# A change to a kernel

A Trainium2 kernel in Tile. Each change is traced through the code before it is run; then its result is given, and at the end why.

## The inputs

From the reference program:

~~~python
D_MODEL = 1024
BATCH = 1
SEQ = 512
DEPTH = 1
GRID_W = 64
DILATED_GROUPS = ((128, 1), (512, 4), (2048, 16))
N_GROUPS_A = len(DILATED_GROUPS)
HEADS_PER_GROUP_A = 8
HEAD_DIM_A = 64
N_HEADS_A = N_GROUPS_A * HEADS_PER_GROUP_A
GROUP_WIDTH_A = HEADS_PER_GROUP_A * HEAD_DIM_A
A_QKV_WIDTH = 3 * N_HEADS_A * HEAD_DIM_A
BAND_BLK = 64
N_HEADS_B = 8
N_KV_B = 2
GQA_GROUP_B = N_HEADS_B // N_KV_B
HEAD_DIM_B = 128
B_Q_WIDTH = N_HEADS_B * HEAD_DIM_B
B_KV_WIDTH = N_KV_B * HEAD_DIM_B
ROPE_THETA = 10000.0
Q_BLOCK = 128
N_BRANCHES = 2
GATE_WIDTH = N_BRANCHES * D_MODEL
IN_WIDTH = A_QKV_WIDTH + B_Q_WIDTH + 2 * B_KV_WIDTH + GATE_WIDTH
N_BUCKETS = 32
MAX_DISTANCE = 1024
D_FF = 2816
EPS = 1e-6
NEG_INF = -1e30
kernel_name = 'hybrid_dilated_axial_gqa_macaron'
_drawn_inputs = setup_inputs
def setup_inputs(seed: int = 0) -> dict:
    key = jax.random.key(seed)
    ks = jax.random.split(key, 24)
    f32 = jnp.float32
    def w(k, shape, fan_in):
        return jax.random.normal(k, shape, f32) * (fan_in ** -0.5)
    def gain(k, shape):
        return 1.0 + 0.05 * jax.random.normal(k, shape, f32)
    L, D = DEPTH, D_MODEL
    return {
        'x': jax.random.normal(ks[0], (BATCH, SEQ, D), f32),
        'ffn1_norm': gain(ks[1], (L, D)),
        'ffn1_w1': w(ks[2], (L, D, D_FF), D),
        'ffn1_w3': w(ks[3], (L, D, D_FF), D),
        'ffn1_w2': w(ks[4], (L, D_FF, D), D_FF),
        'mix_norm': gain(ks[5], (L, D)),
        'w_in': w(ks[6], (L, D, IN_WIDTH), D),
        'b_gate': 0.02 * jax.random.normal(ks[7], (L, GATE_WIDTH), f32),
        'q_norm': gain(ks[8], (L, HEAD_DIM_B)),
        'k_norm': gain(ks[9], (L, HEAD_DIM_B)),
        'rel_bias': 0.5 * jax.random.normal(ks[10], (N_BUCKETS, N_HEADS_A), f32),
        'w_branch_a': w(ks[11], (L, GROUP_WIDTH_A, D), GROUP_WIDTH_A),
        'w_branch_b': w(ks[12], (L, B_Q_WIDTH, D), B_Q_WIDTH),
        'w_out': w(ks[13], (L, D, D), D),
        'ffn2_norm': gain(ks[14], (L, D)),
        'ffn2_w1': w(ks[15], (L, D, D_FF), D),
        'ffn2_w3': w(ks[16], (L, D, D_FF), D),
        'ffn2_w2': w(ks[17], (L, D_FF, D), D_FF),
        'final_norm': gain(ks[18], (D,)),
    }
def setup_inputs(seed=0):
    import zlib
    import numpy as np
    out = dict(_drawn_inputs(seed))
    spreads = {}
    factors = {'mix_norm': 7.809, 'b_gate': 8.0, 'q_norm': 8.0, 'k_norm': 8.0, 'ffn2_norm': 2.898}
    for name, (base, spread) in spreads.items():
        noise = np.random.default_rng([zlib.crc32(name.encode()), seed]).standard_normal(out[name].shape)
        drawn = base * np.exp(spread * noise) if base else spread * noise
        out[name] = __import__('jax').numpy.asarray(drawn.astype(out[name].dtype))
    for name, factor in factors.items():
        out[name] = (out[name] * factor).astype(out[name].dtype)
    return out
~~~

## The kernel

This version passes the check below.

~~~python
import math
from contextlib import ExitStack
import numpy as np
import concourse.bass as bass
import concourse.bacc as bacc
import concourse.tile as tile
from concourse import mybir
from concourse.bass_utils import run_bass_kernel_spmd
F32 = mybir.dt.float32
F32R = mybir.dt.float32r
AF = mybir.ActivationFunctionType
ALU = mybir.AluOpType
PSUM = bass.MemoryType.PSUM
DRAM = bass.MemoryType.DRAM
AHEAD = 2
GAP_X = 23
GAP_V = 4
GAP_S = 2
GAP_B = 1
LAG = 1
T = 512
D = 1024
NK = 8
FF = 2816
NF = 22
EPS = 1e-6
GRID_W = 64
N_BUCKETS = 32
MAX_DISTANCE = 1024
NEG = -1e30
V0, V1, V2 = 383, 255, 255
NV = V0 + V1 + V2
HD_A = 64
HD_B = 128
G_FFN1, G_MIX, G_FFN2, G_FIN, G_BG = 0, 8, 16, 24, 32
GP = 896
NP = GP + 1024
def tile_at(li):
    if li < 4:
        return 256 * li, (256 if li < 3 else 128), (0 if li < 3 else 64)
    return GP + 256 * (li - 4), 256, 256
def f32(t):
    return t.bitcast(F32)
class Layer:
    def __init__(self, ctx, tc, a):
        self.tc, self.nc, self.a = tc, tc.nc, a
        ctx.enter_context(tc.manual_schedule(engines={mybir.EngineType.PE}))
        pool = lambda n, **k: ctx.enter_context(tc.tile_pool(name=n, **k))
        self.dram = pool("dram", bufs=1, space=DRAM)
        self.cst = pool("cst", bufs=1)
        self.wp = pool("wp", bufs=3)
        self.tmp = pool("tmp", bufs=4)
        self.psm = pool("psm", bufs=4, space=PSUM)
        self.psa = pool("psa", bufs=4, space=PSUM)
        nc = self.nc
        c = self.cst
        self.x = [c.tile([128, T], F32, name=f"x{d}") for d in range(NK)]
        self.par = c.tile([128, 48], F32, name="par")
        nc.scalar.dma_start(self.par, a["par"])
        self.ident = c.tile([128, 128], F32, name="ident")
        self.ones = c.tile([128, 1], F32, name="ones")
        nc.vector.memset(self.ones, 1.0)
        self.mhalf = c.tile([128, 4], F32, name="mhalf")
        nc.vector.memset(self.mhalf, -0.5)
        nc.scalar.activation(self.ones, self.ones, AF.Copy)
        self.r = c.tile([128, 8], F32, name="r")
        self.R = c.tile([128, T], F32, name="R")
        self.acc = c.tile([128, T], F32, name="acc")
        self.open_h()
        self.gate_d = self.dram.tile([16, 128, T], F32, name="gate_d")
        self.items = ([("v", g) for g in range(3)] + [("qk", h) for h in range(4)] + [("g", j) for j in range(6)]
                      + [("b", 0), ("g", 6), ("g", 7), ("b", 1), ("b", 2)] + [("g", j) for j in range(8, 16)])
        span = {"v": ("wav", 4), "qk": ("waq", 6), "g": ("wg", 1), "b": ("wb", 4)}
        self.order = [("w13a", i) for i in range(2 * NF)] + [("w2a", i) for i in range(NF)]
        for kind, n in self.items:
            name, m = span[kind]
            self.order += [(name, m * n + i) for i in range(m)]
        self.order += [("wab", i) for i in range(12)] + [("wo", i) for i in range(8)]
        self.order += [("w13b", i) for i in range(2 * NF)] + [("w2b", i) for i in range(NF)]
        self.ready, self.used = [], 0
    def open_h(self):
        self.hctx = ExitStack()
        hp = self.hctx.enter_context(self.tc.tile_pool(name="hp", bufs=1, side="right", reuse_waits="tile"))
        self.hH = [hp.tile([128, T], F32R, name=f"hH{d}") for d in range(NK)]
        self.hL = [hp.tile([128, T], F32R, name=f"hL{d}") for d in range(NK)]
    def split(self, dst_pool, src, shape, tagH, tagL):
        nc = self.nc
        H = dst_pool.tile(shape, F32R, tag=tagH, name=tagH)
        L = dst_pool.tile(shape, F32R, tag=tagL, name=tagL)
        nc.scalar.copy(H, src)
        nc.vector.tensor_sub(L, src, f32(H))
        return H, L
    def prefetch(self):
        name, n = self.order[len(self.ready)]
        raw = self.wp.tile([128, 1024], F32, tag="wr", name="wr")
        self.nc.sync.dma_start(raw, self.a[name][n])
        self.ready.append(self.split(self.wp, raw, [128, 1024], "wh", "wl"))
    def weights(self, name, n):
        assert self.order[self.used] == (name, n), (self.order[self.used], name, n)
        while len(self.ready) < min(len(self.order), self.used + 1 + AHEAD):
            self.prefetch()
        self.used += 1
        return self.ready[self.used - 1]
    def mm3(self, out, lH, lL, rH, rL, start, stop):
        mm = self.nc.tensor.matmul
        mm(out, lH, rH, start=start, stop=False)
        mm(out, lH, rL, start=False, stop=False)
        mm(out, lL, rH, start=False, stop=stop)
    def bank(self):
        return self.psm.tile([128, T], F32, tag="mm", name="mm")
    def aux(self, name):
        return self.psa.tile([128, T], F32, tag="aux", name=name)
    def feat(self, name, n, done):
        ps = self.bank()
        H, L = self.weights(name, n)
        for k in range(NK):
            s = slice(128 * k, 128 * k + 128)
            self.mm3(ps, H[:, s], L[:, s], self.hH[k], self.hL[k], k == 0, k == NK - 1)
            if k == NK - 1:
                done(ps)
            yield
    def pair(self, name, done):
        ws = [self.weights(name, c) for c in range(2)]
        banks = [self.bank() for _ in ws]
        for k in range(NK):
            s = slice(128 * k, 128 * k + 128)
            for c, (H, L) in enumerate(ws):
                self.mm3(banks[c], H[:, s], L[:, s], self.hH[k], self.hL[k], k == 0, k == NK - 1)
                if k == NK - 1:
                    done[c](banks[c])
                yield
    def token(self, name, n, toks, done):
        banks = [self.bank() for _ in toks]
        for c in range(4):
            H, L = self.weights(name, n + c)
            for j, (b, tok) in enumerate(zip(banks, toks)):
                for kk in range(2):
                    k = 2 * c + kk
                    s = slice(512 * kk, 512 * kk + 512)
                    self.mm3(b, tok(self.hH[k]), tok(self.hL[k]), H[:, s], L[:, s], k == 0, k == NK - 1)
                    if k == NK - 1:
                        done(j, b)
                    yield
    def block(self, name, n):
        if n % 8 == 0:
            self.cur = self.weights(name, n // 8)
        s = slice(128 * (n % 8), 128 * (n % 8) + 128)
        return self.cur[0][:, s], self.cur[1][:, s]
    def blocks(self, name, rows):
        n = 0
        for pairs, done in rows:
            ps = self.bank()
            for k, pair in enumerate(pairs):
                self.mm3(ps, *self.block(name, n), *pair, k == 0, k == len(pairs) - 1)
                n += 1
            done(ps)
    @staticmethod
    def weave(main, fill):
        for n in main:
            for _ in range(n):
                next(fill, None)
    def norm_h(self, d, g):
        nc = self.nc
        gc = self.par[:, g + d:g + d + 1]
        nc.scalar.activation(self.hH[d], self.x[d], AF.Copy, scale=gc)
        nc.vector.scalar_tensor_tensor(self.hL[d], self.x[d], gc, f32(self.hH[d]), op0=ALU.mult, op1=ALU.subtract)
    def norm_sq(self, d):
        nc = self.nc
        if d == 0:
            nc.scalar.activation(self.acc, self.x[d], AF.Square)
        else:
            sq = self.tmp.tile([128, T], F32, tag="sq", name="sq", bufs=2)
            nc.scalar.activation(sq, self.x[d], AF.Square)
            eng = nc.vector if d >= NK - 2 else nc.gpsimd
            eng.tensor_add(self.acc, self.acc, sq)
    def rpow(self, dst, src, inv):
        nc = self.nc
        n = dst.shape[-1]
        ms = self.tmp.tile([128, 4], F32, tag="ms", name="ms")[:, :n]
        nc.vector.tensor_scalar(ms, src, inv, EPS, op0=ALU.mult, op1=ALU.add)
        nc.gpsimd.tensor_tensor(dst, ms, self.mhalf[:, :n], op=ALU.pow)
    def stat_r(self, parts=None, tiles=range(4)):
        ps = self.aux("stat")
        todo = [(src, i) for src in parts or [self.acc[:, :]] for i in tiles]
        for n, (src, i) in enumerate(todo):
            c = 128 * (i - tiles[0]) if src.shape[-1] < T else 128 * i
            self.nc.tensor.matmul(ps[:, i:i + 1], src[:, c:c + 128], self.ones, start=n == 0, stop=n == len(todo) - 1)
        s = slice(tiles[0], tiles[-1] + 1)
        self.rpow(self.r[:, s], ps[:, s], 1.0 / D)
    def stat_R(self, tiles=range(4)):
        nc = self.nc
        pr = self.aux("rb")
        for i in tiles:
            nc.tensor.transpose(pr[:, 128 * i:128 * i + 128], self.r[:, i:i + 1].to_broadcast([128, 128]), self.ident)
        s = slice(128 * tiles[0], 128 * tiles[-1] + 128)
        nc.scalar.copy(self.R[:, s], pr[:, s])
    def stat_p(self):
        nc = self.nc
        nc.vector.tensor_copy(self.Rp.rearrange("p (r m) -> p r m", r=4), self.R.rearrange("p (m r) -> p r m", r=4))
        pr = self.aux("rps")
        for r in range(4):
            nc.tensor.transpose(pr[:, r:r + 1], self.Rp[0:1, 128 * r:128 * r + 128], self.ident[0:1, 0:1])
        nc.vector.tensor_copy(self.r[:, 4:8], pr[:, 0:4])
    def ffn(self, s, gnext, hooks, out=None):
        nc, tc = self.nc, self.tc
        with tc.tile_pool(name="g", bufs=1, reuse_waits="tile") as gp:
            g, t = [], {}
            def done1(ps):
                t[1] = self.tmp.tile([128, T], F32, tag="t", name="t1")
                nc.vector.tensor_mul(t[1], ps, self.R)
                nc.scalar.activation(t[1], t[1], AF.Silu)
            def done3(ps):
                t3 = self.tmp.tile([128, T], F32, tag="t", name="t3")
                nc.vector.tensor_mul(t3, ps, self.R)
                self.pin = nc.gpsimd.tensor_mul(t3, t[1], t3)
                g.append(self.split(gp, t3, [128, T], f"gH{len(g)}", f"gL{len(g)}"))
            held = []
            def later(fn):
                return lambda ps: fn(ps) if held is None else held.append((fn, ps))
            def up():
                if s == "a":
                    yield from self.pair("w13a", (later(done1), later(done3)))
                for f in range(s == "a", NF):
                    yield from self.feat("w13" + s, 2 * f, later(done1))
                    yield from self.feat("w13" + s, 2 * f + 1, later(done3))
            def down(d, ps):
                nc.vector.scalar_tensor_tensor(self.x[d], ps, 0.5, self.x[d], op0=ALU.mult, op1=ALU.add)
                if out is None:
                    self.norm_h(d, gnext)
                    self.norm_sq(d)
                    return
                self.norm_sq(d)
                nc.scalar.activation(self.x[d], self.x[d], AF.Copy, scale=self.par[:, gnext + d:gnext + d + 1])
            for n, _ in enumerate(up()):
                if n in hooks:
                    hooks[n]()
                    if hooks[n] == self.stat_R:
                        for fn, ps in held:
                            fn(ps)
                        held = None
            rows = [(g, lambda ps, d=d: down(d, ps)) for d in range(NK)]
            if out is None:
                self.blocks("w2" + s, rows)
                return
            self.blocks("w2" + s, rows[:-1])
            d = NK - 1
            ws = [self.block("w2" + s, d * NF + f) for f in range(NF)]
            halves = []
            def tail(hf):
                cs = slice(256 * hf, 256 * hf + 256)
                tiles = range(2 * hf, 2 * hf + 2)
                self.stat_r([self.acc[:, :], halves[hf]], tiles)
                yield
                self.stat_R(tiles)
                for e in range(NK):
                    y = self.x[e][:, cs]
                    (nc.gpsimd if e in (1, 4) else nc.vector).tensor_mul(y, y, self.R[:, cs])
                    (nc.scalar if hf and e % 2 else nc.sync).dma_start(out[e][:, cs], y)
                yield
            first = None
            for hf in range(2):
                cs = slice(256 * hf, 256 * hf + 256)
                ps = self.bank()
                for f in range(NF):
                    self.mm3(ps[:, 0:256], *ws[f], g[f][0][:, cs], g[f][1][:, cs], f == 0, f == NF - 1)
                    if hf and f in (4, 11):
                        next(first)
                xs = self.x[d][:, cs]
                nc.vector.scalar_tensor_tensor(xs, ps[:, 0:256], 0.5, xs, op0=ALU.mult, op1=ALU.add)
                sq = self.tmp.tile([128, 256], F32, tag="sqh", name="sqh", bufs=2)
                nc.scalar.activation(sq, xs, AF.Square)
                nc.scalar.activation(xs, xs, AF.Copy, scale=self.par[:, gnext + d:gnext + d + 1])
                halves.append(sq)
                first = first or tail(0)
            for _ in tail(1):
                pass
    def bias_load(self, bp):
        nc = self.nc
        self.bt = {}
        for k, shape in (("rel_bias", [32, 24]), ("onehot", [32, NV]), ("vmask", [8, NV])):
            self.bt[k] = bp.tile(shape, F32, name=k)
            nc.sync.dma_start(self.bt[k], self.a[k])
        self.bt["v"] = bp.tile([8, NV], F32, name="v")
        self.zd = self.dram.tile([8, 128, NV], F32, name="zd")
        self.vd = self.dram.tile([8, NV], F32, name="vd")
    def bias_rows(self):
        nc = self.nc
        v, o = self.bt["v"], 0
        for g, n in enumerate((V0, V1, V2)):
            ps = self.aux("bps")
            nc.tensor.matmul(ps[:8, :n], self.bt["rel_bias"][:, 8 * g:8 * g + 8], self.bt["onehot"][:, o:o + n], start=True, stop=True)
            nc.vector.scalar_tensor_tensor(v[:, o:o + n], ps[:8, :n], 8.0, self.bt["vmask"][:, o:o + n], op0=ALU.mult, op1=ALU.add)
            o += n
        nc.gpsimd.dma_start(self.vd, v)
    def bias_spread(self, h):
        src = self.vd[h]
        with self.tc.issue_after(self.pin.ins):
            self.nc.gpsimd.dma_start(self.zd[h], bass.AP(tensor=src.tensor, offset=src.offset, ap=[[0, 128], [1, NV]]))
    def stream(self):
        nc = self.nc
        for kind, n in self.items:
            if kind == "v":
                toks = [(lambda t, r=r: t[:, r:T:4]) if n else (lambda t, r=r: t[:, 128 * r:128 * r + 128]) for r in range(4)]
                def done(j, b, g=n):
                    rc = self.r[:, j + (4 if g else 0):j + (5 if g else 1)]
                    if j % 2:
                        nc.vector.tensor_scalar(self.V[g][:, j, :], b, rc, None, op0=ALU.mult)
                    else:
                        nc.scalar.activation(self.V[g][:, j, :], b, AF.Copy, scale=rc)
                yield from self.token("wav", 4 * n, toks, done)
            elif kind == "qk":
                qk = {}
                for j, (part, g) in enumerate([(0, 0), (1, 0), (0, 1), (1, 1), (0, 2), (1, 2)]):
                    def done(ps, part=part, g=g):
                        t = self.ap.tile([128, T], F32, tag="qk", name="qk", bufs=10)
                        if g == 0:
                            nc.vector.tensor_mul(t, ps, self.R)
                        else:
                            nc.vector.tensor_mul(t.rearrange("p (r m) -> p r m", r=4),
                                                 ps.rearrange("p (m r) -> p r m", r=4),
                                                 self.Rp.rearrange("p (r m) -> p r m", r=4))
                        qk[part, g] = t
                    yield from self.feat("waq", 6 * n + j, done)
                self.qk[n] = qk
            elif kind == "g":
                def done(ps, j=n):
                    z = self.tmp.tile([128, T], F32, tag="t", name="z")
                    nc.vector.tensor_mul(z, ps, self.R)
                    nc.sync.dma_start(self.gate_d[j], z)
                yield from self.feat("wg", n, done)
            else:
                toks = [(lambda t, i=i: t[:, 128 * i:128 * i + 128]) for i in range(4)]
                yield from self.token("wb", 4 * n, toks, lambda i, b, grp=n: self.rope(grp, i, b))
            self.past.add((kind, n))
    def until(self, fill, item):
        while item not in self.past:
            next(fill)
    def scores_a(self, hp, res):
        nc, ap, qk = self.nc, self.ap, self.qk[hp]
        W = []
        for h in range(2):
            w = ap.tile([128, T], F32, tag="W", name="W", bufs=3)
            src = self.zd[2 * hp + h]
            nc.sync.dma_start(w[:, 0:256], bass.AP(tensor=src.tensor, offset=src.offset + 127, ap=[[NV - 1, 128], [1, 256]]))
            nc.sync.dma_start(w[:, 256:512].rearrange("p (a c) -> p a c", a=2),
                              bass.AP(tensor=src.tensor, offset=src.offset + V0 + 127, ap=[[NV - 1, 128], [V1, 2], [1, 128]]))
            W.append(w)
        P = [ap.tile([128, NP], F32, tag="P", name="P", bufs=2) for _ in range(2)]
        MX = ap.tile([128, 8, 2], F32, tag="MX", name="MX", bufs=2)
        SO = ap.tile([128, 2, 8, 4], F32, tag="SO", name="SO", bufs=2)
        for pair in range(4):
            banks = [self.aux("S") for _ in range(2)]
            heads = []
            for h in range(2):
                hs, ps, mv = slice(64 * h, 64 * h + 64), banks[h], []
                for u in range(2):
                    li = 2 * pair + u
                    n, o = tile_at(li)[1], 256 * u
                    if li < 3:
                        mv.append((ps[:, o:o + n], qk[0, 0][hs, 64 + 128 * li:192 + 128 * li],
                                   qk[1, 0][hs, 128 * li:128 * li + 256]))
                    elif li == 3:
                        mv += [(ps[64 * e:64 * e + 64, o:o + 128], qk[0, 0][hs, 448 * e:448 * e + 64],
                                qk[1, 0][hs, 384 * e:384 * e + 128]) for e in range(2)]
                    else:
                        c = slice(128 * (li - 4), 128 * (li - 4) + 128)
                        mv += [(ps[:, o + 128 * (g - 1):o + 128 * g], qk[0, g][hs, c], qk[1, g][hs, c]) for g in (1, 2)]
                heads.append(mv)
            for both in zip(*heads):
                for args in both:
                    nc.tensor.matmul(*args, start=True, stop=True)
            for h in range(2):
                for u in range(2):
                    li = 2 * pair + u
                    off, n, w0 = tile_at(li)
                    nc.vector.tensor_tensor_reduce(P[h][:, off:off + n], banks[h][:, 256 * u:256 * u + n], W[h][:, w0:w0 + n],
                                                   HD_A ** -0.5, -3e38, op0=ALU.add, op1=ALU.max,
                                                   accum_out=MX[:, li, h:h + 1])
            yield GAP_S
        for h in range(2):
            nc.vector.tensor_scalar(SO[:, 0, :, h], MX[:, :, h], -1.0, None, op0=ALU.mult)
            for li in range(8):
                off, n, _ = tile_at(li)
                sl = P[h][:, off:off + n]
                nc.scalar.activation(sl, sl, AF.Exp, bias=SO[:, 0, li, h:h + 1], scale=1.0,
                                     accum_out=SO[:, 0, li, 2 + h:3 + h])
        d0 = self.dram.tile([T, 4], F32, name=f"d0_{hp}")
        d1 = self.dram.tile([T, 4], F32, name=f"d1_{hp}")
        nview = lambda d: d[64:448].rearrange("(i p) s -> p i s", p=128)
        pview = lambda d: d.rearrange("(p r) s -> p r s", r=4)
        q = nc.sync
        q.dma_start(nview(d0), SO[:, 0, 0:3, :])
        for e in range(2):
            q.dma_start(d0[448 * e:448 * e + 64], SO[64 * e:64 * e + 64, 0, 3, :])
        q.dma_start(pview(d1), SO[:, 0, 4:8, :])
        q.dma_start(SO[:, 1, 4:8, :], pview(d0))
        q.dma_start(SO[:, 1, 0:3, :], nview(d1))
        for e in range(2):
            q.dma_start(SO[64 * e:64 * e + 64, 1, 3, :], d1[448 * e:448 * e + 64])
        MN = ap.tile([128, 8, 2], F32, tag="MN", name="MN", bufs=2)
        nc.vector.tensor_tensor(MN, SO[:, 0, :, 0:2], SO[:, 1, :, 0:2], op=ALU.min)
        E = ap.tile([128, 2, 8, 2], F32, tag="E", name="E", bufs=2)
        for s in range(2):
            nc.vector.tensor_sub(E[:, s], MN, SO[:, s, :, 0:2])
        nc.scalar.activation(E, E, AF.Exp)
        L = ap.tile([128, 2, 8, 2], F32, tag="L", name="L", bufs=2)
        nc.vector.tensor_mul(L, E, SO[:, :, :, 2:4])
        nc.vector.tensor_add(MN, L[:, 0], L[:, 1])
        nc.vector.reciprocal(MN, MN)
        F = ap.tile([128, 8, 2], F32, tag="F", name="F", bufs=2)
        nc.vector.tensor_mul(F, E[:, 0], MN)
        res += [P, F]
        yield GAP_X
    def values_a(self, hp, P, F):
        nc, ap, V = self.nc, self.ap, self.V
        po = self.bank()
        pend = []
        def flush():
            for both in zip(*pend.pop(0)):
                for oc, v, p, st, sp in both:
                    nc.tensor.matmul(oc, v, p, start=st, stop=sp)
        def scale(stage):
            for h in range(2):
                for li in (2 * stage, 2 * stage + 1):
                    off, n, _ = tile_at(li)
                    sl = P[h][:, off:off + n]
                    nc.vector.tensor_scalar(sl, sl, F[:, li, h:h + 1], None, op0=ALU.mult)
        scale(0)
        for stage in range(4):
            nb = 3 if stage == 1 else 4
            c0 = 512 * stage if stage < 2 else GP + 512 * (stage - 2)
            heads = []
            for h in range(2):
                ps = self.aux("T")
                pt = ap.tile([128, T], F32, tag="PT", name="PT", bufs=4)
                for b in range(nb):
                    nc.tensor.transpose(ps[:, 128 * b:128 * b + 128], P[h][:, c0 + 128 * b:c0 + 128 * b + 128], self.ident)
                cp = nc.scalar.copy if h else nc.vector.tensor_copy
                cp(pt[:, :128 * nb], ps[:, :128 * nb])
                fs = slice(128 * hp + 64 * h, 128 * hp + 64 * h + 64)
                out = po[64 * h:64 * h + 64]
                vt = lambda g, j: V[g][:, j, fs]
                pc = lambda b, n=128, o=0: pt[:, 128 * b + o:128 * b + o + n]
                qn = lambda i: out[:, 64 + 128 * i:192 + 128 * i]
                if stage == 0:
                    mv = [(qn(0), vt(0, 0), pc(0)), (qn(0), vt(0, 1), pc(1)), (qn(1), vt(0, 1), pc(2)), (qn(1), vt(0, 2), pc(3))]
                elif stage == 1:
                    mv = [(qn(2), vt(0, 2), pc(0)), (qn(2), vt(0, 3), pc(1)), (out[:, 0:64], vt(0, 0), pc(2, 64)),
                          (out[:, 448:512], vt(0, 3), pc(2, 64, 64))]
                else:
                    r0 = 2 * (stage - 2)
                    mv = [(out[:, r0 + u // 2:T:4], vt(1 + u % 2, r0 + u // 2), pc(u)) for u in range(4)]
                heads.append([(*m, stage == 0 and n == 0, stage == 3 and n == 3) for n, m in enumerate(mv)])
            pend.append(heads)
            if len(pend) > 1:
                flush()
            if stage < 3:
                scale(stage + 1)
            yield GAP_V
        flush()
        nc.scalar.copy(self.oH[hp], po)
        nc.vector.tensor_sub(self.oL[hp], po, f32(self.oH[hp]))
    def rope_tables(self, bp):
        nc, a = self.nc, self.a
        cs = bp.tile([128, 4, 2, 64], F32, name="cs")
        nc.sync.dma_start(cs, a["cs"])
        gq = bp.tile([128, 2, 2, 64], F32, name="gq")
        nc.sync.dma_start(gq, a["gqk"])
        self.tabs = []
        for w in range(2):
            GC = bp.tile([128, 4, 2, 64], F32, name=f"GC{w}")
            GS = bp.tile([128, 4, 2, 64], F32, name=f"GS{w}")
            for i in range(4):
                for half in range(2):
                    for dst, e in ((GC, 0), (GS, 1)):
                        nc.vector.scalar_tensor_tensor(dst[:, i, half], gq[:, w, half], 1.0 if w else HD_B ** -0.5, cs[:, i, e],
                                                       op0=ALU.mult, op1=ALU.mult)
            self.tabs.append((GC, GS))
        self.bp = bp
        self.roped = {}
    def rope(self, grp, i, b):
        nc, bp = self.nc, self.bp
        nh = 2 if grp == 0 else 4
        GC, GS = self.tabs[1 if grp == 0 else 0]
        rc = self.r[:, i:i + 1]
        w = 128 * nh
        xk = bp.tile([128, T], F32, tag="xk", name="xk", bufs=4)
        nc.scalar.activation(xk[:, :w], b[:, :w], AF.Copy, scale=rc)
        if grp == 0:
            nc.scalar.activation(self.vH[:, i, :], b[:, 256:512], AF.Copy, scale=rc)
            nc.vector.scalar_tensor_tensor(self.vL[:, i, :], b[:, 256:512], rc, f32(self.vH)[:, i, :], op0=ALU.mult, op1=ALU.subtract)
        sq = self.tmp.tile([128, T], F32, tag="sq", name="sqb", bufs=2)
        nc.scalar.activation(sq[:, :w], xk[:, :w], AF.Square)
        ss = self.tmp.tile([128, 4], F32, tag="ss", name="ss")
        nc.vector.tensor_reduce(ss[:, :nh], sq[:, :w].rearrange("p (h d) -> p h d", d=128), axis=mybir.AxisListType.X, op=ALU.add)
        rs = self.tmp.tile([128, 4], F32, tag="rs", name="rs")
        self.rpow(rs[:, :nh], ss[:, :nh], 1.0 / HD_B)
        x4 = xk[:, :w].rearrange("p (h e d) -> p h e d", h=nh, e=2)
        bc = lambda t: t[:, i].unsqueeze(1).to_broadcast([128, nh, 2, 64])
        xa = bp.tile([128, 4, 2, 64], F32, tag="xa", name="xa", bufs=2)[:, :nh]
        xb = bp.tile([128, 4, 2, 64], F32, tag="xb", name="xb", bufs=2)[:, :nh]
        nc.vector.tensor_mul(x4, x4, rs[:, :nh].unsqueeze(2).unsqueeze(3).to_broadcast([128, nh, 2, 64]))
        nc.vector.tensor_mul(xa, x4, bc(GC))
        nc.gpsimd.tensor_mul(xb, x4, bc(GS))
        nc.vector.tensor_sub(x4[:, :, 0], xa[:, :, 0], xb[:, :, 1])
        nc.vector.tensor_add(x4[:, :, 1], xb[:, :, 0], xa[:, :, 1])
        self.roped[grp, i] = xk
    def rope_t(self, grp, first, gap):
        nc = self.nc
        nh = 2 if grp == 0 else 4
        dH = self.kH if grp == 0 else self.qH[:, 4 * (grp - 1):4 * grp]
        dL = self.kL if grp == 0 else self.qL[:, 4 * (grp - 1):4 * grp]
        for i in range(4):
            yield gap if i else first
            xk = self.roped.pop((grp, i))
            w = 128 * nh
            pt = self.aux("Tq")
            for h in range(nh):
                nc.tensor.transpose(pt[:, 128 * h:128 * h + 128], xk[:, 128 * h:128 * h + 128], self.ident)
            pv = pt[:, :w].rearrange("p (h t) -> p h t", t=128)
            s = slice(128 * i, 128 * i + 128)
            nc.scalar.copy(dH[:, :, s], pv)
            nc.vector.tensor_sub(dL[:, :, s], pv, f32(dH)[:, :, s])
    def attn_b(self, pp):
        nc = self.nc
        qH, qL, kH, kL, vH, vL = self.qH, self.qL, self.kH, self.kL, self.vH, self.vL
        P, po, pend = {}, {}, []
        def score(h, i):
            ps = self.aux("Sb")
            s = slice(128 * i, 128 * i + 128)
            self.mm3(ps, qH[:, h, s], qL[:, h, s], kH[:, h // 4, :], kL[:, h // 4, :], True, True)
            nm = pp.tile([128, 1], F32, tag="nm", name="nm", bufs=4)
            nc.vector.tensor_reduce(nm, ps, axis=mybir.AxisListType.X, op=ALU.max, negate=True)
            p = pp.tile([128, T], F32, tag="P", name="Pb", bufs=8 + LAG)
            lq = pp.tile([128, 1], F32, tag="lq", name="lq", bufs=4)
            nc.scalar.activation(p, ps, AF.Exp, bias=nm, scale=1.0, accum_out=lq)
            nc.vector.reciprocal(lq, lq)
            nc.vector.tensor_scalar(p, p, lq, None, op0=ALU.mult)
            P[h, i] = p
        def flip(h, k):
            pt = self.aux("Tb")
            for j in range(4):
                nc.tensor.transpose(pt[:, 128 * j:128 * j + 128], P[h, j][:, 128 * k:128 * k + 128], self.ident)
            H, L = self.split(pp, pt, [128, T], "PTH", "PTL")
            fs = slice(128 * (h // 4), 128 * (h // 4) + 128)
            pend.append((h, k, vH[:, k, fs], vL[:, k, fs], H, L, k == 0, k == 3))
        def value():
            h, k, *args = pend.pop(0)
            if k == 0:
                po[h] = self.bank()
            self.mm3(po[h], *args)
            if k == 3:
                nc.scalar.copy(qH[:, h, :], po[h])
                nc.vector.tensor_sub(qL[:, h, :], po[h], f32(qH)[:, h, :])
        for s in range(37 + LAG):
            if s < 32:
                score(s // 4, s % 4)
            t = s - 4 - LAG
            if 0 <= t < 32:
                flip(t // 4, t % 4)
            if pend and t > 0:
                value()
            yield GAP_B
        assert not pend
    def mixer(self):
        nc, tc = self.nc, self.tc
        self.past, self.qk = set(), {}
        fill = self.stream()
        with tc.tile_pool(name="oA", bufs=1, reuse_waits="tile") as oa:
            self.oH = [oa.tile([128, T], F32R, name=f"oH{h}") for h in range(4)]
            self.oL = [oa.tile([128, T], F32R, name=f"oL{h}") for h in range(4)]
            with tc.tile_pool(name="A", bufs=1, reuse_waits="tile") as ap:
                self.ap = ap
                self.Rp = ap.tile([128, T], F32, name="Rp")
                self.V = [ap.tile([128, 4, 512], F32, name=f"V{g}") for g in range(3)]
                for n, fn in ((7, self.stat_r), (5, self.stat_R), (5, self.stat_p)):
                    for _ in range(n):
                        next(fill)
                    fn()
                for hp in range(4):
                    self.until(fill, ("qk", hp))
                    res = []
                    self.weave(self.scores_a(hp, res), fill)
                    self.weave(self.values_a(hp, *res), fill)
            self.until(fill, ("g", 5))
            with tc.tile_pool(name="B", bufs=1, reuse_waits="tile") as bp:
                self.qH = bp.tile([128, 8, T], F32R, name="qH")
                self.qL = bp.tile([128, 8, T], F32R, name="qL")
                with tc.tile_pool(name="KV", bufs=1, reuse_waits="tile") as kv:
                    self.kH = kv.tile([128, 2, T], F32R, name="kH")
                    self.kL = kv.tile([128, 2, T], F32R, name="kL")
                    self.vH = kv.tile([128, 4, 256], F32R, name="vH")
                    self.vL = kv.tile([128, 4, 256], F32R, name="vL")
                    with tc.tile_pool(name="Bp", bufs=1, reuse_waits="tile") as b2:
                        self.rope_tables(b2)
                        self.until(fill, ("b", 0))
                        self.weave(self.rope_t(0, 4, 4), fill)
                        self.until(fill, ("b", 1))
                        self.weave(self.rope_t(1, 6, 6), fill)
                        self.until(fill, ("b", 2))
                        self.weave(self.rope_t(2, 6, 6), fill)
                    with tc.tile_pool(name="Ba", bufs=2, reuse_waits="tile") as pp:
                        self.weave(self.attn_b(pp), fill)
                for _ in fill:
                    pass
                self.hctx.close()
                with tc.tile_pool(name="M", bufs=1, reuse_waits="tile") as mp:
                    mH = [mp.tile([128, T], F32R, name=f"mH{d}") for d in range(NK)]
                    mL = [mp.tile([128, T], F32R, name=f"mL{d}") for d in range(NK)]
                    m = {}
                    def gate(j):
                        z = mp.tile([128, T], F32, tag="z", name="zg", bufs=4)
                        nc.sync.dma_start(z, self.gate_d[j])
                        nc.scalar.activation(z, z, AF.Sigmoid, bias=self.par[:, G_BG + j:G_BG + j + 1])
                        return z
                    def done_a(d, ps):
                        m[d] = mp.tile([128, T], F32, tag="ma", name="ma", bufs=2)
                        nc.vector.tensor_mul(m[d], ps, gate(d))
                    def done_b(d, ps):
                        z = gate(NK + d)
                        nc.vector.tensor_mul(z, ps, z)
                        nc.vector.tensor_add(z, z, m[d])
                        nc.scalar.copy(mH[d], z)
                        nc.vector.tensor_sub(mL[d], z, f32(mH[d]))
                    def done_o(d, ps):
                        nc.vector.tensor_add(self.x[d], self.x[d], ps)
                        self.norm_h(d, G_FFN2)
                        self.norm_sq(d)
                    oa_p = list(zip(self.oH, self.oL))
                    ob_p = [(self.qH[:, k, :], self.qL[:, k, :]) for k in range(8)]
                    rows = []
                    for d in range(NK):
                        rows += [(oa_p, lambda ps, d=d: done_a(d, ps)), (ob_p, lambda ps, d=d: done_b(d, ps))]
                    self.blocks("wab", rows)
                    self.open_h()
                    mm = list(zip(mH, mL))
                    self.blocks("wo", [(mm, lambda ps, d=d: done_o(d, ps)) for d in range(NK)])
    def layer(self, out):
        nc, tc = self.nc, self.tc
        raws = [self.wp.tile([128, 1024], F32, tag="wr", name="wr") for _ in range(2)]
        self.ready = [tuple(self.wp.tile([128, 1024], F32R, tag=t, name=t) for t in ("wh", "wl")) for _ in range(2)]
        for d in range(NK):
            nc.sync.dma_start(self.x[d], self.a["x"][d])
            if d % 2 == 0:
                s = slice(128 * d, 128 * d + 256)
                for c in range(2):
                    nc.sync.dma_start(raws[c][:, s], self.a["w13a"][c][:, s])
            self.norm_h(d, G_FFN1)
            if d % 2 == 0:
                for raw, (H, L) in zip(raws, self.ready):
                    nc.scalar.copy(H[:, s], raw[:, s])
                    nc.vector.tensor_sub(L[:, s], raw[:, s], f32(H)[:, s])
        nc.sync.dma_start(self.ident, self.a["ident"])
        def squares():
            for d in range(NK):
                self.norm_sq(d)
        with tc.tile_pool(name="bt", bufs=1, side="right") as bp:
            hooks = {8: squares, 22: self.stat_r, 26: self.stat_R, 40: lambda: self.bias_load(bp), 60: self.bias_rows}
            for h in range(8):
                hooks[80 + 16 * h] = lambda h=h: self.bias_spread(h)
            self.ffn("a", G_MIX, hooks)
        self.mixer()
        self.ffn("b", G_FIN, {7: self.stat_r, 12: self.stat_R}, out)
        self.hctx.close()
def t5_bucket(rel):
    n = N_BUCKETS // 2
    e = n // 2
    ab = np.abs(rel)
    af = np.maximum(ab, 1).astype(np.float32)
    large = e + (np.log(af / e) / math.log(MAX_DISTANCE / e) * (n - e)).astype(np.int32)
    large = np.minimum(large, n - 1)
    return np.where(rel > 0, n, 0) + np.where(ab < e, ab, large)
def constants():
    d0 = np.arange(V0) - 191
    d1 = np.arange(V1) - 127
    d2 = np.arange(V2) - 127
    rel = np.concatenate([d0, 4 * d1, 4 * d2])
    ok = np.concatenate([np.abs(d0) <= 64, np.abs(d1) <= 64, d2 % 4 == 0])
    onehot = (np.arange(N_BUCKETS)[:, None] == t5_bucket(rel)[None, :]).astype(np.float32)
    vmask = np.broadcast_to(np.where(ok, 0.0, 8.0 * NEG).astype(np.float32), (8, NV))
    t = np.arange(T)
    freq = (10000.0 ** (-np.arange(32) / 32)).astype(np.float32)
    ang = np.concatenate([(t // GRID_W).astype(np.float32)[:, None] * freq,
                          (t % GRID_W).astype(np.float32)[:, None] * freq], axis=-1).astype(np.float64)
    cs = np.stack([np.cos(ang), np.sin(ang)], axis=1).astype(np.float32)
    cs = cs.reshape(4, 128, 2, 64).transpose(1, 0, 2, 3)
    return {"onehot": onehot, "vmask": vmask, "cs": cs, "ident": np.eye(128, dtype=np.float32)}
def feat_chunks(w):
    k, n = w.shape
    return w.reshape(k // 128, 128, n // 128, 128).transpose(2, 1, 0, 3).reshape(n // 128, 128, k)
def block_chunks(w):
    k, n = w.shape
    b = w.reshape(k // 128, 128, n // 128, 128).transpose(2, 0, 1, 3).reshape(-1, 8, 128, 128)
    return b.transpose(0, 2, 1, 3).reshape(-1, 128, 1024)
def token_chunks(w):
    k, n = w.shape
    return w.reshape(4, 2, 128, n // 512, 512).transpose(3, 0, 2, 1, 4).reshape(-1, 128, 1024)
def arrange(inp):
    p = {k: np.asarray(v) for k, v in inp.items()}
    out = constants()
    out["x"] = p["x"][0].T.reshape(NK, 128, T)
    col = lambda v: v.reshape(-1, 128).T
    par = np.concatenate([col(p["ffn1_norm"][0]), col(p["mix_norm"][0]), col(p["ffn2_norm"][0]),
                          col(p["final_norm"]), col(p["b_gate"][0])], axis=1)
    out["par"] = par
    out["rel_bias"] = p["rel_bias"]
    half = np.concatenate([np.arange(0, 128, 2), np.arange(1, 128, 2)])
    gqk = np.stack([p["q_norm"][0][half], p["k_norm"][0][half]]).reshape(1, 2, 2, 64)
    out["gqk"] = np.broadcast_to(gqk, (128, 2, 2, 64))
    for s, n in (("a", 1), ("b", 2)):
        w1 = feat_chunks(p[f"ffn{n}_w1"][0])
        w3 = feat_chunks(p[f"ffn{n}_w3"][0])
        out["w13" + s] = np.stack([w1, w3], axis=1).reshape(2 * NF, 128, 1024)
        out["w2" + s] = block_chunks(p[f"ffn{n}_w2"][0])
    w = p["w_in"][0]
    wa = w[:, :4608].reshape(D, 3, 3, 512)
    qk = wa[:, 0:2].reshape(D, 2, 3, 4, 128).transpose(0, 3, 2, 1, 4).reshape(D, 24 * 128)
    out["waq"] = feat_chunks(qk)
    out["wav"] = token_chunks(wa[:, 2].reshape(D, 1536))
    wq = w[:, 4608:5632].reshape(D, 8, 128)[:, :, half].reshape(D, 1024)
    wk = w[:, 5632:5888].reshape(D, 2, 128)[:, :, half].reshape(D, 256)
    out["wb"] = token_chunks(np.concatenate([wk, w[:, 5888:6144], wq], axis=1))
    out["wg"] = feat_chunks(w[:, 6144:])
    out["wab"] = block_chunks(np.concatenate([p["w_branch_a"][0], p["w_branch_b"][0]], axis=0))
    out["wo"] = block_chunks(p["w_out"][0])
    return {k: np.ascontiguousarray(v) for k, v in out.items()}
def emit(tc, aps, out):
    with ExitStack() as ctx:
        Layer(ctx, tc, aps).layer(out)
def kernel(**inputs):
    arrays = arrange(inputs)
    nc = bacc.Bacc("TRN2", target_bir_lowering=False, num_devices=1)
    aps = {k: nc.dram_tensor(f"in_{k}", v.shape, mybir.dt.from_np(v.dtype), kind="ExternalInput").ap()
           for k, v in arrays.items()}
    out = nc.dram_tensor("out_y", (NK, 128, T), F32, kind="ExternalOutput").ap()
    with tile.TileContext(nc) as tc:
        emit(tc, aps, out)
    res = run_bass_kernel_spmd(nc, [{f"in_{k}": v for k, v in arrays.items()}], core_ids=[0])
    y = np.asarray(res.results[0]["out_y"]).reshape(D, T).T
    return np.ascontiguousarray(y)[None]
~~~

## The check

Each version is built for the chip and then run in the instruction-level simulator with its race detector on. The run must end, and the outputs must be finite and agree with the reference within bounds. A version can fail by a data race, a semaphore race, a deadlock, NaN or inf, wrong values, a read of memory that it has not written, or a refusal by the build. The simulator fills memory that was never written with NaN and refuses most reads of bytes that still belong to an earlier tile. Tile gives a tile its slot at its first write; tiles of one tag take their slots in the order in which the code first writes them, while other ready work may be reordered; a deadlock over slots is found when the kernel is built. The race detector takes semaphore waits and drains, with what follows from them, as order. Queue order serves between TensorE's matmuls and transposes, except in the row-tile case below; on another engine it does not order a compute instruction's write after an earlier compute instruction's read, whatever the distance. It also counts as data races, when nothing orders them, two engines on one PSUM bank and 32-partition quadrant, reads included; two matmuls from different row tiles of one tiling mode into one bank and quadrant; and two Pool instructions in which different Q7 cores both read or both write the same 16 partitions, the cores being counted from each operand's start partition. A wait on an engine's compute instruction covers its earlier compute instructions. Most reads of SBUF or PSUM bytes last written under another tensor's name are refused, padding included.

## Change 1, to the kernel above

~~~diff
--- before.py
+++ after.py
@@ -13,7 +13,7 @@
 PSUM = bass.MemoryType.PSUM
 DRAM = bass.MemoryType.DRAM
 AHEAD = 2
-GAP_X = 23
+GAP_X = 28
 GAP_V = 4
 GAP_S = 2
 GAP_B = 1
@@ -312,7 +312,7 @@
                 qk = {}
                 for j, (part, g) in enumerate([(0, 0), (1, 0), (0, 1), (1, 1), (0, 2), (1, 2)]):
                     def done(ps, part=part, g=g):
-                        t = self.ap.tile([128, T], F32, tag="qk", name="qk", bufs=10)
+                        t = self.ap.tile([128, T], F32, tag="qk", name="qk", bufs=9)
                         if g == 0:
                             nc.vector.tensor_mul(t, ps, self.R)
                         else:
@@ -339,13 +339,13 @@
         nc, ap, qk = self.nc, self.ap, self.qk[hp]
         W = []
         for h in range(2):
-            w = ap.tile([128, T], F32, tag="W", name="W", bufs=3)
+            w = ap.tile([128, T], F32, tag="W", name="W", bufs=2)
             src = self.zd[2 * hp + h]
             nc.sync.dma_start(w[:, 0:256], bass.AP(tensor=src.tensor, offset=src.offset + 127, ap=[[NV - 1, 128], [1, 256]]))
             nc.sync.dma_start(w[:, 256:512].rearrange("p (a c) -> p a c", a=2),
                               bass.AP(tensor=src.tensor, offset=src.offset + V0 + 127, ap=[[NV - 1, 128], [V1, 2], [1, 128]]))
             W.append(w)
-        P = [ap.tile([128, NP], F32, tag="P", name="P", bufs=2) for _ in range(2)]
+        P = [ap.tile([128, NP], F32, tag="P", name="P", bufs=4) for _ in range(2)]
         MX = ap.tile([128, 8, 2], F32, tag="MX", name="MX", bufs=2)
         SO = ap.tile([128, 2, 8, 4], F32, tag="SO", name="SO", bufs=2)
         for pair in range(4):
@@ -410,7 +410,6 @@
         F = ap.tile([128, 8, 2], F32, tag="F", name="F", bufs=2)
         nc.vector.tensor_mul(F, E[:, 0], MN)
         res += [P, F]
-        yield GAP_X
     def values_a(self, hp, P, F):
         nc, ap, V = self.nc, self.ap, self.V
         po = self.bank()
@@ -577,11 +576,17 @@
                     for _ in range(n):
                         next(fill)
                     fn()
+                held = None
                 for hp in range(4):
                     self.until(fill, ("qk", hp))
                     res = []
                     self.weave(self.scores_a(hp, res), fill)
-                    self.weave(self.values_a(hp, *res), fill)
+                    if held:
+                        self.weave(self.values_a(hp - 1, *held), fill)
+                    held = res
+                for _ in range(GAP_X):
+                    next(fill)
+                self.weave(self.values_a(3, *held), fill)
             self.until(fill, ("g", 5))
             with tc.tile_pool(name="B", bufs=1, reuse_waits="tile") as bp:
                 self.qH = bp.tile([128, 8, T], F32R, name="qH")
~~~

### Trace

1. The diff, in order.
 - `GAP_X` goes from 23 to 28 and counts `next(fill)` steps.
 - Tag `qk` in pool `A` goes from `bufs=10` to 9 (2048 B each).
 - Tag `W` goes from 3 to 2 (2048 B each).
 - Tag `P` goes from 2 to 4 (`NP` = 1920 floats, 7680 B each).
 - `yield GAP_X` leaves the end of `scores_a`.
 - The `hp` loop now runs `scores_a(hp)` and then `values_a(hp - 1)`. After the loop come 28 plain steps of `fill` and `values_a(3)`. PSUM tag `mm` (`po` and the stream's banks) and tag `aux` are touched through the new order.

2. Space while pool `A` is open, in bytes per partition.
 - `cst`: 8 x 2048 + 192 + 512 + 3 x 32 + 2 x 2048 = 21280.
 - `wp`: 9 x 4096 = 36864.
 - `tmp`: `sq` 4096, `ms` 128, `t` 8192, `sqh` 2048, `ss` 128, `rs` 128, which makes 14720.
 - `hp`: 32768. `oA`: 16384.
 - `A`: `Rp` 2048, `V` 24576, `qk` 18432, `W` 4096, `P` 30720, small tiles 128 + 512 + 128 + 256 + 256 + 128 = 1408, `PT` 8192, which makes 89472.
 - The sum is 211488. The Trainium skill's SBUF page gives 224 KiB less 16 KiB of scratch, about 208 KiB, so about 1.3 KB is left. That is tight, but it fits on the printed numbers. Pool `bt` has closed by then.

3. Does `qk` with 9 slots block? `until(fill, ("qk", hp))` returns inside the `next` that adds the item to `past`, and that same call runs one step of the next item. `scores_a(hp)` then steps 2 after each of four pairs. The next head's first `done` comes at step 8 of its feature: 1 + 2 + 2 + 2 = 7 steps have run before pair 3's yield, so step 8 falls after all score matmuls of `hp` are issued. No tile of the next head is written before the last reader of this head is in TensorE's order. Nine slots suffice here.

4. Does `W` with 2 slots block? The two `W` tiles of `hp + 1` are written by `q`-side DMAs after the `tensor_tensor_reduce` reads of `hp`, which depend on earlier score matmuls, `W` loads and `P` slots. The wait points backwards and closes.

5. Do `P` and `F` survive one extra turn? In iteration `hp` the order is scores(`hp`), values(`hp - 1`). `P` of `hp` takes the slots of `P` of `hp - 2`, last read by the transposes of values(`hp - 2`) in iteration `hp - 1`, already issued. `F` with 2 slots follows the same pattern. `MX`, `SO`, `MN`, `E` and `L` are used only inside `scores_a`. `held` carries `[P, F]`, matching `values_a(self, hp, P, F)`, and `hp - 1` picks the right `oH` and `V` slice. These close.

6. Where does the stream stand in each trip? A `qk` item is 6 x 8 = 48 steps.
 - Trip 0: after `until`, 1 step into `qk` 1; scores bring 9; no values.
 - Trip 2: 1 into `qk` 3; scores 9; values(1) adds 4 x 4 = 16, giving 25. That is short of 48, so trip 3's `until` runs the rest and lands 1 step into `("g", 0)`.
 - Trip 3: 1, then scores 9, then values(2) 25.
 - The new loop adds 28: 53.
 - values(3) would add 16: 69.

7. What lies at those positions? The items after `qk` 3 are six gate items, `("g", 0)` to `("g", 5)`, of 8 steps each: 48. Step 49 enters `("b", 0)`. In the old code the last trip came to 1 + 8 + 23 + 16 = 48, so it ended exactly at the gates' end. The new count passes that point by 5 before `values_a(3)` starts. The question is what `("b", 0)` holds.

8. First question: does `rope` run before `self.tabs`, `self.bp` and `self.vH` exist? `token` calls `done` only at `k == NK - 1`, that is `c` = 3, `kk` = 1. For `j` = 0 that is step 26 of the item. The new order reaches at most 69 - 48 = 21 steps of it inside this region, so `rope` is not called early. No Python error arises there.

9. Second question: the PSUM slots. `token` does `banks = [self.bank() for _ in toks]` with four tokens, so four tiles of tag `mm`, while `psm` has `bufs=4`. First writes come at steps 1, 3, 5 and 7 of the item, for `j` = 0, 1, 2, 3. At overall step 53, item step 5, banks 0, 1 and 2 have had their first write, each with only `k` = 0 (and `k` = 1 for `j` = 0 and 1) in its accumulation.

10. `values_a(3)` then does `po = self.bank()`, a fifth tile of the tag. Its stage 0 issues transposes into `aux` banks, and `len(pend) > 1` is false, so there is no `flush`. `yield GAP_V` runs item steps 6 to 9; step 7 writes bank 3. All four `mm` slots now belong to `("b", 0)`. Stage 1 appends again and calls `flush()`, whose first matmul is `po`'s first write and needs a fifth slot.

11. Who would free one? The four banks are read only by `rope` from `done(j, b)`, after the `k` = 7 matmuls, item steps 26, 28, 30 and 32. Those matmuls are emitted after `values_a(3)` ends, through the later `until(fill, ("b", 0))`. TensorE is under `manual_schedule(engines={mybir.EngineType.PE})`, so its program order is kept: `po`'s matmul stands before the `k` = 7 matmuls. `po` waits for a release that needs later instructions on its own queue. No other tile can yield the slot, because the gates' banks were freed earlier and are the very slots that `("b", 0)` took.

12. Could the order differ, with `po` taking its slot first? Tiles of a tag are first written in code order, and `po`'s first write comes after bank 3's. The earlier calls, values(0) to values(2), meet only single-bank `feat` items (25 steps at most into `qk` or gates), so `po` plus one or two banks fit there. Only the last call meets the token item.

13. Weighing: the SBUF total is close but fits, the smaller tags close, and the `P` rotation is sound. The fault met on every schedule is the `mm` slot cycle between `po` of `values_a(3)` and the four open banks of `("b", 0)`, caused by `GAP_X` steps that run past `("g", 5)`. The forecast is a deadlock over slots, found while the kernel is being built.

Verdict before the run: it deadlocks (chance of passing: 4 in 100).

### Result

The version deadlocked.

~~~text
DeadlockException: Deadlock detected!
Tile wh_4810 (needed by I-4812, InstTensorCopy from kernel.py::90) is waiting for a slot of tag 'wh' (without tag= or offset=, a tile's tag is its name) of pool 'wp' (bufs=3); all of that tag's slots are held by wh_4640, wh_4677, wh_4730.
Tile mm_4696 (needed by I-4749, InstMatmult from kernel.py::420) is waiting for a slot of tag 'mm' (without tag= or offset=, a tile's tag is its name) of pool 'psm' (bufs=4); all of that tag's slots are held by mm_4671, mm_4672, mm_4673, mm_4674.
Tile wr_5072 (needed by I-5073, InstDMACopy from kernel.py::96) is waiting for a slot of tag 'wr' (without tag= or offset=, a tile's tag is its name) of pool 'wp' (bufs=3); all of that tag's slots are held by wr_4808, wr_4926, wr_5033.
If the tiles on a line above must be live at the same time, raise bufs= for their tag or give some of them another tag.
  line 741, in kernel: with tile.TileContext(nc) as tc:
~~~

## Trying a fix

Steps 9 to 11 found it: `mm_4696`, wanted by I-4749 at line 420, is `po` of `values_a(3)`; its holders `mm_4671` to `mm_4674` are the four banks of `("b", 0)`. A repair must keep 25 + `GAP_X` + 16 within 48 gate steps, hence 7.

~~~diff
--- before.py
+++ after.py
@@ -14,5 +14,5 @@
 DRAM = bass.MemoryType.DRAM
 AHEAD = 2
-GAP_X = 28
+GAP_X = 7
 GAP_V = 4
 GAP_S = 2
~~~

The last trip counts 1 + 8 + 16 + 7 + 16 = 48, the position where the original kernel ended, so only single-bank gate items meet `po`, and its final `flush()` precedes every bank of `("b", 0)`. The delayed `values_a` and larger `P` remain. Memory is unchanged at 211488 of about 212,800 bytes. A remaining risk is a second fault in the rotated order that the deadlock hid; the backward-pointing waits on `qk`, `W`, `P` and `F` make it unlikely. Chance of passing: 90 in 100.

The patched version passed the check.

The pass confirms that 7 ends the slot cycle and that the rotated order is sound for this check; it was not run on a chip. The patch cures the fault and gives up 21 of the 28 stream steps before `values_a(3)`. "must keep 25 + `GAP_X` + 16 within 48" is too strict: `po`'s last flush need only precede step 55, the fourth bank's first write, so by the count 13 would do.

## Why change 1 failed

The deciding rule comes from the code: `manual_schedule` keeps TensorE's order, so a tile that TensorE writes first cannot wait for a slot whose release needs a matmul placed later in that order. `po` and four open token banks need five slots of `bufs=4`. Before the change the last trip ended at 1 + 8 + 23 + 16 = 48, so `po`'s last matmul came before `("b", 0)` opened.

On a chip. The build stops while the instructions are being ordered, so no program exists and nothing reaches a chip.

The trace in hindsight. No correction to the trace is needed on the deciding points: steps 9 to 11 hold, and steps 6 and 7 supplied the counts that lead there, 53 and 48. The patched version keeps `qk` at 9, `W` at 2 and `P` at 4, so its pass shows that these sizes fit in SBUF, as step 2 forecast, and that the slot waits of steps 3 to 5 close. No step rested on left-out lines.

To carry over. When a gap that advances an interleaved stream is lengthened or moved, count which item the stream has reached at each later first write of a shared PSUM tag. Where TensorE's order is kept, none of its matmuls may make the first write of a tile while every slot of the tag is held by tiles whose release needs a later matmul. Here that means that `po`'s last matmul must come before the fourth bank's first write, or `po`'s first matmul only after a bank of the item has had its last one.
